# A change to a kernel

A Trainium2 kernel in raw Bass. Each change is traced through the code before it is run; then its result is given, and at the end why.

## The inputs

From the reference program:

~~~python
D_MODEL = 1024
BATCH = 1
SEQ = 256
DEPTH = 2
CHUNK = 64
Q_BLOCK = 128
N_MIXERS = 3
N_HEADS = 16
HEAD_DIM = D_MODEL // N_HEADS
INNER = N_HEADS * HEAD_DIM
IDX_HEADS = 8
IDX_DIM = 64
TOPK_MAX = 256
DIFF_HEADS = N_HEADS // 2
DIFF_DIM = HEAD_DIM
ROPE_THETA = 10000.0
LN_EPS = 1e-5
RMS_EPS = 1e-5
ALPHA = (2.0 * DEPTH) ** 0.25
BETA = (8.0 * DEPTH) ** -0.25
A_IN = 4 * INNER + IDX_HEADS * IDX_DIM + IDX_HEADS + IDX_DIM
B_IN = 4 * INNER
C_IN = 4 * INNER
N_MEM = 256
GRID_W = 64
EPS = 1e-6
FOURIER_GROUPS = 4
FOURIER_GROUP_DIM = D_MODEL // 8
FOURIER_WIDTH = FOURIER_GROUPS * FOURIER_GROUP_DIM
NA_HEADS = 4
NA_HEAD_DIM = D_MODEL // 8
NA_WIDTH = NA_HEADS * NA_HEAD_DIM
NA_KH = 8
NA_KW = 16
AB_IN_WIDTH = FOURIER_WIDTH + 3 * NA_WIDTH
AB_OUT_WIDTH = FOURIER_WIDTH + NA_WIDTH
CONV_WIDTH = 3
XA_HEADS = 4
XA_HEAD_DIM = D_MODEL // XA_HEADS
D_FF = 2 * D_MODEL
N_EVEN = (DEPTH + 1) // 2
N_ODD = DEPTH // 2
_drawn_inputs = setup_inputs
def setup_inputs(seed=0):
    out = dict(first_inputs(seed))
    for name, value in second_inputs(seed + 1).items():
        if name != "x":
            out[name + "_2"] = value
    return out
def setup_inputs(seed=0):
    import zlib
    import numpy as np
    out = dict(_drawn_inputs(seed))
    spreads = {}
    factors = {'rpb_2': 8.0, 'xa_norm_g_2': 3.354, 'ffn_conv_b_2': 3.534}
    for name, (base, spread) in spreads.items():
        noise = np.random.default_rng([zlib.crc32(name.encode()), seed]).standard_normal(out[name].shape)
        drawn = base * np.exp(spread * noise) if base else spread * noise
        out[name] = __import__('jax').numpy.asarray(drawn.astype(out[name].dtype))
    for name, factor in factors.items():
        out[name] = (out[name] * factor).astype(out[name].dtype)
    return out
~~~

## The kernel

This version passes the check below. Parts that the changes do not touch are left out, as marked.

~~~python
import math
from contextlib import ExitStack
import numpy as np
import concourse.bass as bass
from concourse import mybir
F32 = mybir.dt.float32
F32R = mybir.dt.float32r
ALU = mybir.AluOpType
ACT = mybir.ActivationFunctionType
P = 128
D = 1024
S = 256
KT = D // P
# ... lines 14 to 45 left out
def schedule():
    phases, at, count = {}, 0, {"act": 0, "dve": 0}
    order = []
    def add(name, chunks, reader, outs=None, deep=1, wide=False, apart=False):
        nonlocal at
        p = Phase()
        p.name, p.n0, p.n, p.deep, p.reader = name, at, chunks, deep, reader
        p.outs = outs if outs is not None else chunks // deep
        p.base = count[reader]
        p.end = p.base + p.outs
# ... lines 56 to 58 left out
        p.before = order[-2] if len(order) >= 2 else None
        p.pair = 0 if p.prev is None else p.prev.pair if p.prev.apart else 2 - p.prev.pair
# ... lines 61 to 67 left out
    add("va", 4, "act", wide=True)
    add("attA", 0, "dve", 8)
    add("oa", 4, "dve")
# ... lines 71 to 104 left out
PH, NCHUNK = schedule()
HALF = KT * P
# ... lines 107 to 118 left out
TOKBASE = bases(("qi", 1), ("qa", 2), ("ka", 2), ("va", 2), ("vb0", 1), ("vb1", 1), ("zf", 1), ("vn", 1), ("vx0", 2), ("vx1", 2), ("fd1", 2))
XBASE = bases(*[(u, 4) for u in ("first", "B", "mix0", "xa0", "ffn0", "mix1", "xa1", "ffn1")])
GBASE = bases(("A", 8), ("B", 8), ("ffn0", 8), ("conv", 4), ("ffn1", 8))
YBASE = bases(("A", 8), ("B", 8), ("F", 4), ("N", 4), ("X0", 4), ("ffn0", 8), ("conv", 4), ("X1", 4), ("ffn1", 8))
UBASE = bases(("A", 16), ("N", 4), ("X0", 4), ("X1", 4))
OBASE = bases(("A", 16), ("B", 16), ("F", 4), ("N", 4), ("X0", 4), ("X1", 4))
# ... lines 125 to 131 left out
def build(nc, w, xt, memt, vecs, cst, wkw, dft, rpb, gain, out):
    ctx = ExitStack()
    with ctx:
# ... lines 135 to 139 left out
        wh = sb("wh", [P, 2, 2, HALF], F32R)
        wl = sb("wl", [P, 2, 2, HALF], F32R)
        h = sb("h", [P, KT, S])
        xx = sb("xx", [P, 2, KT, S], F32R)
        yy = sb("yy", [P, 2, 2 * KT, S], F32R)
        xh, xl = [xx[:, q, :, :] for q in range(2)]
        yh, yl = [yy[:, q, :, :] for q in range(2)]
        qz = sb("qz", [P, NH, S])
        kt = sb("kt", [P, KT, S])
        v = sb("v", [P, 2, D])
        gt = sb("gt", [P, KT, S])
# ... lines 151 to 171 left out
        bank = [banks[:, i, :] for i in range(8)]
        k_scratch = nc.dram_tensor("k_scratch", [2, P, KT * S], F32, kind="Internal").ap()
        m_scratch = nc.dram_tensor("m_scratch", [2, P, KT * S], F32, kind="Internal").ap()
# ... lines 175 to 183 left out
        def b3(i):
            return bank[i][:, :].rearrange("p (a b) -> p a b", a=2)
# ... lines 186 to 190 left out
        KIW = HD + IH
        kiw = v[:, :, :].rearrange("p a b -> p (a b)")[:, 0:KT * KIW].rearrange("p (k n) -> p k n", k=KT)
# ... lines 193 to 206 left out
        out_tok = kt[:, :, :].rearrange("p a b -> p (a b)").rearrange("p (t n) -> p t n", t=2)
        gain_row = gflat[:, 0:D]
        m_raw = v[:, :, :].rearrange("p a b -> p (a b)").rearrange("p (k s) -> p k s", k=KT)
        FULL = (slice(0, S), slice(S, 2 * S))
        NEAR = (slice(0, P), slice(P, P + S))
        score, selneg = wk(8), wk(9)
        def rows(name):
            return NEAR if name == "A" else FULL
        def depth(name):
            return (3, 4, 5) if name == "A" else (2, 2, 3)
# ... lines 217 to 222 stand in the diff
        fourth = [qz[:, 8 + 2 * i:10 + 2 * i, :].rearrange("p a b -> p (a b)") for i in range(2)]
        def turned(name, a):
            if name == "A":
                return (wk(4), wk(5), fourth[0], fourth[1])[a % 4]
            return wk(4 + a % 2)
        def turned_kept(name):
            return 4 if name == "A" else 2
        def z_kept(a):
            return (wk(2), wk(3), wk(6), wk(7), third[0])[a % 5]
        def z_args(a):
            return (wk(8), wk(9), third[1], fourth[0])[a % 4]
        def logit_bank(name, a):
# ... lines 235 to 242 stand in the diff
            q = p.pair ^ 2 * (o % 2)
            return banks[:, q:q + 2, 0:S], banks[:, q:q + 2, S:2 * S]
        cpad = [work[:, 516 * i:516 * i + 516].rearrange("p (a b) -> p a b", a=2) for i in range(2)]
        raw_full = [sem(f"raw_full{i}") for i in range(RAW_SLOTS)]
        first_half = sem("first_half")
        x_in = [sem(f"x_in{i}") for i in range(2)]
        const_in, kiw_in = sem("const_in"), sem("kiw_in")
        mem_in, m_saved, m_back = sem("mem_in"), sem("m_saved"), sem("m_back")
        k_saved, k_back = sem("k_saved"), sem("k_back")
        rpb_in, dft_in, stored = sem("rpb_in"), sem("dft_in"), sem("stored")
        hi_ready, lo_ready = sem("hi_ready"), sem("lo_ready")
        w_used, tok_full = sem("w_used"), sem("tok_full")
        act_evac, dve_evac = sem("act_evac"), sem("dve_evac")
        evac = {"act": act_evac, "dve": dve_evac}
# ... lines 257 to 266 left out
        y_hi, g_lo, gated_b = sem("y_hi"), sem("g_lo"), sem("gated_b")
# ... lines 268 to 292 left out
        def _(sp):
            def load(n, slot):
                sp.dma_start(raw[:, slot, :, :], w[n]).then_inc(raw_full[slot], 16)
# ... lines 296 to 308 left out
            with sp.Fori(1, 1 + rest // RAW_SLOTS) as i:
                for c in range(RAW_SLOTS):
                    sp.wait_ge(lo_ready, 2 * RAW_SLOTS * i - 2 * RAW_SLOTS + 2 * c + 2)
# ... lines 312 to 314 left out
            for n in range(NCHUNK - rest % RAW_SLOTS, NCHUNK):
                sp.wait_ge(lo_ready, 2 * (n - RAW_SLOTS) + 2)
                load(n, n % RAW_SLOTS)
            for t in range(2):
                for b, done in enumerate((fin_act, fin_dve)):
                    sp.wait_ge(done, t + 1)
                    cols = slice(2 * CW * b, 2 * CW * b + 2 * CW)
                    sp.dma_start(out[:, t, cols], out_tok[:, t, cols]).then_inc(stored, 16)
            sp.wait_ge(stored, 64)
            sp.wait_ge(m_saved, 32)
            sp.wait_ge(k_saved, 32)
        @block.tensor
        def _(pe):
            def enter(p):
                if p.prev is not None and p.prev.apart:
# ... lines 330 to 339 stand in the diff
                        apart = p.apart and not (last and p.deep > 1 and c >= p.deep)
                        n = per * i + (p.n0 + c)
                        slot = (p.n0 + c) % 2
                        o, eighths = place(p, c) if first else (c // p.deep, c % p.deep)
                        b = b3(p.pair + o)
                        if p.apart:
                            b = banks[:, p.pair ^ 2 * o:, :]
                            if first and o and eighths == 0:
                                pe.wait_ge(evac[p.prev.reader], p.prev.end)
                        k0 = eighths * KT
                        early = ready if o == 0 else None
                        if eighths == 0 and not first:
                            pe.wait_ge(evac[p.reader], 2 * i + (p.base + o - 1))
                        def product(k, q, j):
                            kk, part = tile0 + k0 + k, slice(j * P, j * P + P)
                            o_, w_ = (oh, oh, ol)[q], (wh, wl, wh)[q]
                            weights = w_[:, slot, j, k * P:k * P + P]
                            both_open = p.deep > 1 or ready is not None and c == 0
                            if p.apart:
                                at = slice(S, 2 * S) if q == 2 and apart else slice(0, S)
                                return pe.matmul(b[:, j, at], weights, o_[:, kk, :], start=k0 + k == 0 and q == 0,
                                                 stop=k0 + k == KT * p.deep - 1 and q == 2, skip_group_check=True)
                            return pe.matmul(b[:, j, :], weights, o_[:, kk, :],
                                             start=k0 + k == 0 and q == 0 and (j == 0 or not both_open),
                                             stop=k0 + k == KT * p.deep - 1 and q == 2, skip_group_check=both_open)
                        def apart_product(k, j):
                            pe.matmul(b[:, j, :], wh[:, slot, j, k * P:k * P + P], operand[:, :, tile0 + k0 + k, :],
                                      start=k0 + k == 0, stop=False, skip_group_check=True)
                            return pe.matmul(b[:, j, 0:S], wl[:, slot, j, k * P:k * P + P], oh[:, tile0 + k0 + k, :],
                                             start=False, stop=k0 + k == KT * p.deep - 1, skip_group_check=True)
                        def split_wait(j):
                            pe.wait_ge(lo_ready, 2 * n + (j + 1))
                        def steps(j, tiles):
                            if early:
                                for k in tiles:
# ... lines 375 to 377 left out
                                        product(k, q, j)
                            for k in tiles:
                                if early and j == 0:
                                    pe.wait_ge(*early(k0 + k)[1])
                                if apart and not early:
                                    mm = apart_product(k, j)
                                else:
                                    for q in range(2 if early else 0, 3):
                                        mm = product(k, q, j)
                                if k == KT - 1:
                                    mm.then_inc(w_used, 1)
# ... lines 389 to 395 stand in the diff
                                    steps(j, tiles)
                        else:
                            for j in range(2):
                                split_wait(j)
                                steps(j, range(KT))
                rounds = p.n // per
                if p.apart:
                    round_(0, True)
                    if rounds > 2:
                        with pe.Fori(1, rounds - 1) as i:
                            round_(i, False, {}, None)
                    if rounds > 1:
                        round_(rounds - 1, False, hooks, None, last=True)
                elif hooks or p.base < 2:
                    once = rounds if rounds < 3 else 1 + max(c for c, _, _ in hooks) // per
                    for i in range(once):
                        round_(i, i == 0)
                    if once < rounds:
                        with pe.Fori(once, rounds) as i:
                            round_(i, False, {})
                elif rounds == 1:
                    round_(0, True)
                else:
                    with pe.Fori(0, rounds) as i:
                        round_(i, False)
            def project_tokens(name, oh, ol, ready=None, hooks={}, tile0=0, order=(0, 1, 2)):
                p = PH[name]
                enter(p)
                for c in range(p.n):
                    n = p.n0 + c
                    slot = n % 2
                    for half in range(2):
                        early = ready is not None and c < 2
                        if early:
                            hi_, lo_ = ready(4 * c + 2 * half)
                            pe.wait_ge(*hi_)
                            pe.wait_ge(hi_ready, 2 * n + half + 1)
                        else:
                            pe.wait_ge(lo_ready, 2 * n + half + 1)
                        def product(t, e, q, last):
                            k = 4 * (c % 2) + 2 * half + e
                            mm = pe.matmul(bank[p.pair + t][:, :], (oh, oh, ol)[q][:, tile0 + k, t * P:t * P + P],
                                           (wh, wl, wh)[q][:, slot, half, e * 2 * CW:(e + 1) * 2 * CW],
                                           start=k == 0 and q == 0, stop=k == KT - 1 and last, skip_group_check=True)
                            if last and e == 1:
                                if t == 1:
                                    mm.then_inc(w_used, 1)
                                elif half == 1 and c % 2 == 1:
                                    mm.then_inc(tok_full, 1)
# ... lines 445 to 447 left out
                        if early:
                            for q in order:
                                if q == 1:
                                    pe.wait_ge(lo_ready, 2 * n + half + 1)
# ... lines 452 to 456 left out
                        for t in range(2):
# ... lines 458 to 462 left out
                            if (c, half, t) in hooks:
                                hooks[c, half, t]()
            def turn_stream(t):
                if t:
                    pe.wait_ge(h_kept, t)
                else:
                    pe.wait_ge(t_evac, UBASE["X1"] + 4)
                    pe.wait_ge(dve_evac, PH["ox1"].end)
                for k in range(KT):
                    at = P * (k % 4)
                    mm = pe.transpose(bank[6 + k // 4][:, at:at + P], h[:, k, t * P:t * P + P], ident)
                mm.then_inc(h_turned, 1)
            def project_last(ready):
                p = PH["fd1"]
                enter(p)
                for c in range(p.n):
                    n, block, at = p.n0 + c, c // 4, c % 4
                    slot = n % 2
                    if c == 4:
                        pe.wait_ge(evac[p.prev.reader], p.prev.end)
                    for half in range(2):
                        pe.wait_ge(lo_ready, 2 * n + half + 1)
                        for t in range(2):
                            for e in range(2):
                                k = 4 * at + 2 * half + e
                                if block == 0 and t == 0 and e == 0:
                                    for which in ready(k):
                                        pe.wait_ge(*which)
                                for q in range(3):
                                    mm = pe.matmul(bank[(p.pair ^ 2 * block) + t][:, :],
                                                   (yh, yh, yl)[q][:, k, t * P:t * P + P],
                                                   (wh, wl, wh)[q][:, slot, half, e * 2 * CW:(e + 1) * 2 * CW],
                                                   start=k == 0 and q == 0, stop=k == 2 * KT - 1 and q == 2,
                                                   skip_group_check=True)
                            if t == 1:
                                mm.then_inc(w_used, 1)
                            elif half == 1 and at == 3:
                                mm.then_inc(tok_full, 1)
            def stats(name):
                pe.wait_ge(acc_done, ACC[name] + 4)
                for t in range(2):
                    mm = pe.matmul(bank[4][:, t:t + 1], acc[:, t * P:t * P + P], ones[:, 0:1], start=True, stop=True)
                mm.then_inc(st_full, 1)
# ... lines 506 to 514 left out
            def y_ready(key, low, base, tiles):
                return lambda k: ((y_hi, YBASE[key] + k // tiles + 1), (low, base + k // tiles + 1))
# ... lines 517 to 519 left out
            def scores(name, a):
                u = UBASE[name] + a
                if a >= 2:
                    pe.wait_ge(s_read, 2 * (u - 1))
                if name[0] == "X":
                    pe.wait_ge(dve_evac, PH["qx" + name[1]].base + a + 1)
                for t in range(2):
                    part = slice(t * P, t * P + P)
                    if name == "N":
                        ops = [(qz[:, a, part], kt[:, a, :])]
                    else:
                        ops = [(qz[:, 2 * a + j, part], kt[:, 2 * a + j, :]) for j in range(2)]
                    for j, (l, r) in enumerate(ops):
                        mm = pe.matmul(bank[4 + a % 2][:, rows(name)[t]], l, r, start=(j == 0), stop=(j == len(ops) - 1))
# ... lines 534 to 545 stand in the diff
                        mm = pe.matmul(logit_bank("A", a)[:, NEAR[t]], qz[r, a // 2, t * P:t * P + P],
                                       kt[r, a // 2, 0:S if t else P], start=True, stop=True)
                        if t == 1:
                            mm.then_inc(s_full, 1)
            def turn_probs(name, a):
                u = UBASE[name] + a
                pe.wait_ge(p_ready, 2 * u + 2)
                if a >= 2:
                    pe.wait_ge(t_evac, u - 1)
                pr = probs(name, a)
                near = name == "A"
                for s in range(2):
                    for t in range(s if near else 0, 2):
                        at = 2 * P * s + P * (t - s if near else t)
                        key = rows(name)[t].start + P * s
                        mm = pe.transpose(bank[6 + a % 2][:, at:at + P], pr[:, key:key + P], ident)
                mm.then_inc(t_full, 1)
            def soft_attention(name, heads, value_ops, group, p, values_in):
# ... lines 564 to 566 left out
                def values(a):
# ... lines 568 to 572 left out
                    for o, sl in value_ops(a, p.pair + g % 2):
                        pe.matmul(o, v[:, 0, sl], wk(4 + a % 2)[:, 0:S], start=True, stop=False)
                        mm = pe.matmul(o, v[:, 1, sl], wk(4 + a % 2)[:, S:2 * S], start=False, stop=True)
                    mm.then_inc(o_full, 1)
                def value_pair(a):
                    pe.wait_ge(t_evac, u0 + a + 2)
                    g = a // 2
                    if g >= 2:
                        pe.wait_ge(dve_evac, p.base + g - 1)
                    b = bank[p.pair + g % 2]
                    for late in range(2):
                        for head in (a, a + 1):
                            r, cols, pr = slice(HD * (head % 2), HD * (head % 2) + HD), slice(HD * head, HD * head + HD), turned(name, head)
                            if late:
                                pe.matmul(b[r, P:S], v[:, 1, cols], pr[:, S:S + P], start=False, stop=True).then_inc(o_full, 1)
                            else:
                                pe.matmul(b[r, 0:S], v[:, 0, cols], pr[:, 0:S], start=True, stop=False)
# ... lines 590 to 595 stand in the diff
                            pe.wait_ge(act_evac, PH[values_in].end)
                            pe.wait_ge(s_read, 2 * (u0 + 3) + 2)
                            enter(p)
                        if t % 2 and t + 1 < heads:
                            score_pair(t + 1, t + 2)
                        if t % 2 == 0:
                            value_pair(t - sums - 1)
                    return
                for t in range(2, heads + sums):
                    if t < heads:
                        scores(name, t)
                    if turns <= t < heads + turns:
                        turn(t - turns)
                    if t == sums:
                        enter(p)
                        pe.wait_ge(act_evac, PH[values_in].end)
# ... lines 612 to 620 left out
            def indexer_keys(t, ks):
                pe.wait_ge(kiw_in, 16)
                for k in ks:
                    mm = pe.matmul(bank[4][:, KIW * t:KIW * t + KIW], h[:, k, t * P:t * P + P], kiw[:, k, :],
                                   start=(k == 0), stop=(k == KT - 1))
                if t == 1 and k == KT - 1:
                    mm.then_inc(kiw_full, 1)
            def turn_unit(u):
# ... lines 629 to 632 left out
                for m in range(4):
                    at = S * (m % 2) + P * t
                    mm = pe.transpose(bank[6 + m // 2][:, at:at + P], wk(2 + u % 2)[:, m * P:m * P + P], ident)
                mm.then_inc(rope_turned, 1)
            def turn_keys():
                pe.wait_ge(rope_done, 3)
                for t in range(2):
                    mm = pe.transpose(bank[5][:, t * P:t * P + P], wk(2)[:, t * P:t * P + P], ident)
                mm.then_inc(rope_turned, 1)
            def indexer_heads(a):
# ... lines 643 to 647 left out
                for t in range(2):
                    for head in (a, a + 1):
                        r = slice(HD * (head % 2), HD * (head % 2) + HD)
                        mm = pe.matmul(bank[4 + head % 2][:, NEAR[t]], qi[r, a // 2, t * P:t * P + P], ki[r, 0:S if t else P],
                                       start=True, stop=True)
                        if t == 1:
                            mm.then_inc(is_full, 1)
# ... lines 655 to 660 left out
            project_tokens("qi", xh, xl, x_ready("first"), order=(0, 2, 1),
                           hooks={(1, i // 2, i % 2): then((indexer_keys, i // 2, half_k[i % 2])) for i in range(4)})
            project_tokens("qa", xh, xl, hooks={
# ... lines 664 to 666 left out
            project_tokens("ka", xh, xl, hooks={
# ... lines 668 to 671 left out
            project("ga", xx, hooks={(1, 0, 2): then((turn_unit, 8)), (1, 1, 3): then((turn_unit, 9)),
                                         (2, 1, 3): lambda: stats("mem")})
            def first_scores():
                pe.wait_ge(rope_kept, 6)
                pe.wait_ge(rb_ready, RBS["mem"] + 1)
                score_pair(0, 1)
            def second_scores():
                pe.wait_ge(act_evac, PH["ga"].end)
                score_pair(2, 3)
            project_tokens("va", xh, xl, hooks={
# ... lines 682 to 688 stand in the diff
            tri = c_("tri")
            LATE = slice(P, S)
            def z_scores(*heads):
                if heads[0] % 4 == 0:
                    pe.wait_ge(act_evac, PH["qkb"].base + heads[0] // 2 + 2)
                if heads[0] >= 2:
                    pe.wait_ge(z_neg, heads[-1] - 1)
                for late in range(2):
                    for a in heads:
                        b, r = logit_bank("B", a), slice(HD * (a % 2), HD * (a % 2) + HD)
# ... lines 699 to 704 left out
            def z_sums(a):
# ... lines 706 to 714 left out
                if a < IN_PARTS:
                    for q in range(2):
                        pe.matmul(b[:, 0:S + P], tri_r[:, :], sp_parts[:, a % 2, q, :], start=q == 0, stop=False,
                                  skip_group_check=True)
                    for q in range(2):
                        mm = pe.matmul(b[:, P:S], ones_r[:, :], sp_parts[:, a % 2, q, S:S + P], start=False, stop=q == 1,
                                       skip_group_check=True)
                else:
                    pe.matmul(b[:, 0:S + P], tri, sp_[:, 0:S + P], start=True, stop=False, skip_group_check=True)
                    mm = pe.matmul(b[:, P:S], ones[:, :], sp_[:, S:S + P], start=False, stop=True, skip_group_check=True)
                mm.then_inc(c_full, 1)
            def z_values(a):
                if a in (0, 8):
                    pe.wait_ge(act_evac, PH["vb1" if a else "vb0"].end)
# ... lines 729 to 732 left out
                b = bank[pb.pair + g % 2]
                for part in range(3):
                    for head in (a, a + 1):
# ... lines 736 to 738 left out
                        elif part == 1:
# ... lines 740 to 743 left out
            hooks = {(2, 0, 7): lambda: z_scores(0, 1)}
            for t in range(B_EARLY):
                c, j = divmod(FIRST_HALF + t, 2)
                if t % 2:
                    late = divmod(FIRST_HALF + t + 1, 2)
                    hooks[late + (0,)] = lambda t=t: z_scores(t + 1, t + 2)
                if t >= 2:
                    hooks[c, j, 4] = lambda t=t: z_sums(t - 2)
                if t >= 6 and t % 2 == 0:
                    hooks[c, j, 2] = lambda t=t: z_values(t - 6)
            assert B_EARLY % 2 and FIRST_HALF + B_EARLY == 2 * PH["qkb"].n
            project("qkb", xx, hooks=hooks)
            hooks = {}
            for t in range(B_EARLY, B_LOOP):
                at = divmod(t - B_EARLY, 2)
                if t % 2:
                    hooks[at + (0,)] = lambda t=t: z_scores(t + 1, t + 2)
                elif t - 6 < NH // 2:
                    hooks[at + (0,)] = lambda t=t: z_values(t - 6)
                hooks[at + (1,)] = lambda t=t: z_sums(t - 2)
            project_tokens("vb1", xh, xl, hooks=hooks)
# ... lines 765 to 771 left out
            project("ob", yy, y_ready("B", g_lo, GBASE["B"], 1))
            project("kx1", yy, tile0=KT, hooks=layer_norm_hooks("1"))
            project_tokens("zf", xh, xl, x_ready("mix0"), {(0, 1, 1): lambda: stats("mix0"), (1, 1, 0): lambda: bcast("mix0")})
            project("qn", xx)
            project("kn", xx)
            project_tokens("vn", xh, xl)
            pe.wait_ge(dve_evac, PH["kn"].end)
            for a in range(2):
                scores("N", a)
            pe.wait_ge(act_evac, PH["zf"].end)
            pe.wait_ge(dft_in, 16)
            pf = PH["fourier"]
            enter(pf)
            def f_tokens(g):
                if g >= 2:
                    pe.wait_ge(f_copied, g - 1)
                for t in range(2):
                    mm = pe.matmul(bank[6 + g % 2][:, 0:S], u_tok[:, t, g * P:g * P + P], dft_s[:, t, :],
                                   start=(t == 0), stop=(t == 1))
                mm.then_inc(f_full, 1)
            def f_channels(g):
# ... lines 793 to 795 left out
                b = bank[pf.pair + g % 2]
# ... lines 797 to 806 left out
            project("oab", yy, mixer_ready)
            for l in "01":
                if l == "1":
                    project("cb", xx, x_ready("mix1"), hooks=norm_hooks("mix1"))
                    project("cc", xx)
                    project("cu", xx)
                    pe.wait_ge(m_back, 32)
                project_tokens("vx" + l, yh, yl, tile0=KT)
                if l == "1":
                    project("oc", yy, y_ready("conv", g_lo, GBASE["conv"], 2))
# ... lines 817 to 821 left out
                project("qx" + l, xx, x_ready("xa" + l),
                        hooks={**norm_hooks("xa" + l), (2, 1, 3): lambda: first_scores(0),
                               (3, 1, 3): lambda: first_scores(1)})
                pa = PH["attX" + l]
                soft_attention("X" + l, 4,
                               lambda a, b: [(b3(b)[:, j, :], slice(CW * a + P * j, CW * a + P * j + P)) for j in range(2)],
                               1, pa, "vx" + l)
                project("ox" + l, yy, y_ready("X" + l, dve_evac, pa.base, 2))
                project("fu" + l, xx, x_ready("ffn" + l), hooks=norm_hooks("ffn" + l))
                if l == "0":
                    project("fg0", xx)
                    project("fd0", yy, y_ready("ffn0", g_lo, GBASE["ffn0"], 2))
                else:
                    project("fg1", xx, hooks={(0, 1, 2): lambda: turn_stream(0), (1, 1, 2): lambda: turn_stream(1)})
                    project_last(y_ready("ffn1", g_lo, GBASE["ffn1"], 2))
        @block.scalar
        def _(act):
            chain = Chain(act, chain_act)
            def hi(h_):
# ... lines 841 to 845 left out
                elif j == 0 or h_ == 1:
                    act.wait_ge(raw_full[n % RAW_SLOTS], 16 * (n // RAW_SLOTS + 1))
                if h_ >= 4:
                    act.wait_ge(w_used, h_ - 3)
                act.activation(wh[:, n % 2, j, :], raw[:, n % RAW_SLOTS, j, :], ACT.Copy).then_inc(hi_ready, 1)
            def chunks(name, evacuate=None, split=0, last=None, hold=False, skip=0, between={}, low=None):
                p = PH[name]
                for c in range(p.n):
                    n = p.n0 + c
# ... lines 855 to 861 left out
                    if low is not None:
                        act.wait_ge(w_used, 2 * n + 2)
                        act.activation(low[:, 2 * c:2 * c + 2, :], apart(p, c)[1], ACT.Copy).then_inc(low_out, 1)
                    if p.wide and evacuate is not None:
                        if c % 2 and c // 2 >= skip:
                            for t in range(2):
                                if t == 0:
                                    act.wait_ge(tok_full, TOKBASE[name] + c // 2 + 1)
                                else:
                                    act.wait_ge(w_used, 2 * n + 2)
                                evacuate(c // 2, t, bank[p.pair + t][:, :])
                    elif c % p.deep == p.deep - 1 and evacuate is not None:
                        if p.reader == "act":
                            act.wait_ge(w_used, 2 * n + 2)
                        evacuate(c // p.deep, b3(p.pair + c // p.deep % 2))
            def rope_raw(u, t, b):
                if u >= 2:
                    act.wait_ge(rope_done, unit_done(u - 2))
                act.activation(wk(4 + u % 2), b, ACT.Copy).then_inc(act_evac, 1)
            def rope_keep(turned, dst):
                act.wait_ge(rope_turned, turned)
                for i in range(2):
                    ins = act.activation(dst[:, 2 * i:2 * i + 2, :], b3(6 + i), ACT.Copy)
# ... lines 885 to 897 left out
            def residual(name, stat, gain, split=0):
                p = PH[name]
                for c in range(p.n):
                    n = p.n0 + c
# ... lines 902 to 921 left out
            def exponentials(name, t):
                u = UBASE[name] + t
                held = 5 if name == "A" else 3
# ... lines 925 to 931 left out
            def turned_out(name, a):
# ... lines 933 to 935 left out
                n = 3 * P if name == "A" else 4 * P
                act.activation(turned(name, a)[:, 0:n], bank[6 + a % 2][:, 0:n], ACT.Copy).then_inc(t_evac, 1)
            def soft_attention(name, heads, high, lag, start=1):
                copies = depth(name)[1]
                for t in range(start, heads + lag):
                    if copies <= t < heads + copies:
                        turned_out(name, t - copies)
                    if t < heads:
                        exponentials(name, t)
                    high(t)
                hi(2 * PH["att" + name].n0 + 2)
# ... lines 947 to 983 left out
            def v_copy(c, t, b):
                act.activation(v[:, t, columns(c)], b, ACT.Copy).then_inc(act_evac, 1)
            def k_copy(c, b):
                act.activation(kt[:, 2 * c:2 * c + 2, :], b, ACT.Copy).then_inc(act_evac, 1)
            def gate(c, b):
                act.activation(gt[:, 2 * c:2 * c + 2, :], b, ACT.Silu).then_inc(act_evac, 1)
            def ga(c, b):
                gate(c, b)
                for m in (2 * c, 2 * c + 1):
                    ins = act.activation(yh[:, KT + m, :], m_raw[:, m, :], ACT.Copy, scale=vc("mem", m))
# ... lines 994 to 996 left out
            def va(c, t, b):
# ... lines 998 to 1003 left out
            chunks("va", va, hold=True, between={
                (0, 1): lambda: spread("mem", rb_m), (1, 1): lambda: exponentials("A", 0),
                (2, 0): lambda: exponentials("A", 1), (2, 1): lambda: exponentials("A", 2),
                (3, 0): lambda: exponentials("A", 3), (3, 1): lambda: (exponentials("A", 4), turned_out("A", 0))})
            soft_attention("A", NH, lambda t: None, 7, start=EARLY)
            act.wait_ge(m_lo, 4)
            act.dma_start(m_scratch[0], yh[:, KT:, :].bitcast(F32).rearrange("p k s -> p (k s)")).then_inc(m_saved, 16)
            act.dma_start(m_scratch[1], yl[:, KT:, :].bitcast(F32).rearrange("p k s -> p (k s)")).then_inc(m_saved, 16)
            chunks("oa")
            def layer_norm(l, filler, gain, stat):
                p = PH[filler]
                for c in range(p.n):
                    n = p.n0 + c
# ... lines 1017 to 1029 left out
            def shifted(l, tiles, gain, stat):
                i = int(l)
                for m in tiles:
# ... lines 1033 to 1040 left out
            def saving(l, evacuate):
                def f(c, *where):
                    evacuate(c, *where)
                    if c == 0 and where[:-1] != (0,):
                        act.wait_ge(dve_evac, PH["kx" + l].end)
                        act.dma_start(k_scratch[int(l)], kt[:, :, :].rearrange("p k s -> p (k s)")).then_inc(k_saved, 16)
                return f
            def q_scaled(c, b):
                act.activation(qz[:, 2 * c:2 * c + 2, :], b, ACT.Copy, scale=HD ** -0.5).then_inc(act_evac, 1)
# ... lines 1050 to 1053 left out
            def keys_out():
                act.wait_ge(dve_evac, PH["kx0"].end)
# ... lines 1056 to 1099 left out
            hi(2 * PH["turnB"].n0 + 2)
# ... lines 1101 to 1105 left out
            def scaled_tokens(dst):
                def f(c, t, b):
                    act.wait_ge(st_pow, POW["mix0"] + 1)
                    act.activation(dst[:, t, columns(c)], b, ACT.Copy, scale=rt[:, t:t + 1]).then_inc(act_evac, 1)
                return f
            def memory_values(c, t, b):
                act.activation(v[:, t, columns(c)], b, ACT.Copy, scale=rt_m[:, t:t + 1]).then_inc(act_evac, 1)
# ... lines 1113 to 1121 left out
            for g in range(6):
# ... lines 1123 to 1127 left out
                if 1 <= g < 5:
# ... lines 1129 to 1132 left out
                    act.activation(f_sums(a), bank[pf.pair + a % 2][:, 0:S], ACT.Copy).then_inc(f_mixed, 1)
# ... lines 1134 to 1137 left out
            def plain_high(name, heads, tiles, first):
                p = PH["att" + name]
                def f(t):
                    if t >= 4:
                        a = t - 4
                        act.wait_ge(o_full, OBASE[name] + a + 1)
                        act.activation(yh[:, first + tiles * a:first + tiles * a + tiles, :],
                                       b3(p.pair + a % 2)[:, 0:tiles, :], ACT.Copy).then_inc(y_hi, 1)
# ... lines 1146 to 1154 left out
            def last():
                p = PH["fd1"]
                for c in range(p.n):
                    for j in range(2):
                        if 2 * c + j >= 2:
                            hi(2 * (p.n0 + c) + 3 + j)
# ... lines 1161 to 1170 left out
            def products(key, name, l=None, meanwhile=None):
                p = PH[name]
                taps, tiles = ("fconv" + l, 16) if l else ("conv_c", 8)
                def centre(c):
# ... lines 1175 to 1181 left out
                    for j in range(2):
                        m = 2 * c + j
                        if l:
                            ins = act.activation(cv[:, j, :], cp[:, j, 1:S + 1], ACT.Identity, scale=vc(taps, tiles + m),
                                                 bias=vc("fbias" + l, m))
                        else:
                            ins = act.activation(cv[:, j, :], cp[:, j, 1:S + 1], ACT.Copy, scale=vc(taps, tiles + m))
# ... lines 1189 to 1199 left out
                for c in range(p.n + 1):
                    n = p.n0 + c
# ... lines 1202 to 1218 left out
                if not l:
                    hi(2 * (p.n0 + p.n) + 6)
                high(p.n - 1)
            for l in "01":
                if l == "1":
                    fd = PH["fd0"]
                    act.wait_ge(w_used, 2 * (fd.n0 + fd.n))
                    act.wait_ge(m_saved, 32)
                    for part, y_ in enumerate((yh, yl)):
                        act.dma_start(y_[:, KT:, :].bitcast(F32).rearrange("p k s -> p (k s)"),
# ... lines 1229 to 1232 left out
                    def first_memory_values():
                        for t in range(2):
                            if t == 0:
                                act.wait_ge(tok_full, TOKBASE["vx1"] + 1)
                            else:
                                act.wait_ge(w_used, 2 * (PH["vx1"].n0 + 1) + 2)
                            memory_values(0, t, bank[PH["vx1"].pair + t][:, :])
# ... lines 1240 to 1257 left out
        def _(dve):
# ... lines 1259 to 1264 left out
            def lo(h_):
# ... lines 1266 to 1269 left out
                dve.tensor_tensor(wl[:, n % 2, j, :], raw[:, n % RAW_SLOTS, j, :],
                                  wh[:, n % 2, j, :].bitcast(F32), ALU.subtract).then_inc(lo_ready, 1)
            def chunks(name, evacuate=None, between=None, split=0, middle=None, hold=False, after=None, ahead=None):
                p = PH[name]
                for c in range(p.n):
                    n = p.n0 + c
# ... lines 1276 to 1284 left out
                    if c % p.deep == p.deep - 1 and evacuate is not None:
                        dve.wait_ge(w_used, 2 * n + 2)
                        evacuate(c // p.deep, apart(p, c) if p.apart else b3(p.pair + c // p.deep % 2))
                    if between is not None:
                        between(c)
            def rotated(src, dst, cos, sin, heads, done):
                if done:
                    dve.wait_ge(rope_done, done)
                a, b = [wk(i)[:, 0:heads * HD].rearrange("p (h i) -> p h i", i=HD) for i in range(2)]
# ... lines 1294 to 1298 left out
            def rotate(u):
                if u == 0:
                    dve.wait_ge(const_in, 32)
                dve.wait_ge(act_evac, u + 1)
# ... lines 1303 to 1342 left out
            def residual(name, use, gain, alpha=None, split=0):
                p = PH[name]
                for c in range(p.n):
                    n = p.n0 + c
# ... lines 1347 to 1351 left out
                    if complete(p, c):
                        o = place(p, c)[0]
                        dve.wait_ge(w_used, 2 * n + 2)
                        hc, b = h[:, 2 * o:2 * o + 2, :], b3(p.pair + o % 2)
# ... lines 1356 to 1360 left out
                        elif alpha is None:
                            dve.tensor_tensor(hc, b, hc, ALU.add).then_inc(dve_evac, 1)
                        else:
                            hf = hc.rearrange("p a b -> p (a b)")
                            dve.scalar_tensor_tensor(hf, hf, alpha, bank[p.pair + o % 2][:, :], ALU.mult,
# ... lines 1366 to 1386 left out
            def soft_attention(name, heads, bias, scale, extra, lag, start=2, done=1):
                for t in range(start, heads + lag):
                    if t < heads:
                        logits(name, t, bias(t), scale)
                    if name == "A":
                        if t < heads + 2:
                            normalise(name, t - 2)
                    elif done < t < heads + 1:
                        normalise(name, t - 1)
                    extra(t)
                lo(2 * PH["att" + name].n0 + 2)
            def gated(key, p, lag):
                def f(t):
                    if t >= lag and (t - lag) % 2 == 0 and (t - lag) // 2 < 8:
                        g = (t - lag) // 2
                        dve.wait_ge(o_full, OBASE[key] + 2 * g + 2)
                        if g >= 2:
                            dve.wait_ge(g_lo, GBASE[key] + g - 1)
                        if key == "B":
                            dve.wait_ge(gated_b, g // 2 + 1)
                        dve.tensor_tensor(wk(10 + g % 2)[:, 0:S], bank[p.pair + g % 2][:, 0:S], gt[:, g, :],
                                          ALU.mult).then_inc(dve_evac, 1)
                return f
            def plain_low(name, tiles, first):
                p = PH["att" + name]
                def f(t):
                    if t >= 4:
                        a = t - 4
                        m = slice(first + tiles * a, first + tiles * a + tiles)
                        dve.wait_ge(y_hi, YBASE[name] + a + 1)
                        dve.tensor_tensor(yl[:, m, :], b3(p.pair + a % 2)[:, 0:tiles, :], yh[:, m, :].bitcast(F32),
# ... lines 1418 to 1454 left out
            def memory_low(c):
                dve.wait_ge(m_hi, c + 1)
                for m in (2 * c, 2 * c + 1):
                    ins = dve.scalar_tensor_tensor(yl[:, KT + m, :], m_raw[:, m, :], vc("mem", m),
                                                   yh[:, KT + m, :].bitcast(F32), ALU.mult, ALU.subtract)
# ... lines 1460 to 1462 left out
            def a_logits(t):
                logits("A", t, selneg, HD ** -0.5)
            def a_normal(t):
                normalise("A", t)
# ... lines 1467 to 1470 left out
            chunks("va", hold=True, after=in_order({
# ... lines 1472 to 1474 left out
            soft_attention("A", NH, lambda a: selneg, HD ** -0.5, gated("A", PH["attA"], 7), 7, start=EARLY + 1)
            def layer_norm(l, filler, use, gain):
                i = int(l)
                p = PH[filler]
                for c in range(p.n):
                    n = p.n0 + c
# ... lines 1481 to 1484 left out
                    if c == 2:
                        dve.wait_ge(bc_full, POW["var" + l] + 1)
                        for m in range(KT):
# ... lines 1488 to 1503 left out
                    dve.wait_ge(w_used, 2 * n + 2)
                    dve.tensor_tensor(kt[:, 2 * c:2 * c + 2, :], b3(p.pair + c % 2),
                                      rb_m[:, :].unsqueeze(1).broadcast_to([P, 2, S]), ALU.mult).then_inc(dve_evac, 1)
            residual("oa", None, None, ALPHA)
# ... lines 1508 to 1550 left out
            lo(2 * PH["turnB"].n0 + 2)
# ... lines 1552 to 1569 left out
            lo(2 * PH["zf"].n0 + 3)
# ... lines 1571 to 1596 left out
            soft_attention("N", 4, lambda a: nabias_of(a), NA_SCALE, plain_low("N", 1, 4), 4, done=2)
            residual("oab", "xa0", "xa0")
            def convolution(key, c, taps, tiles):
# ... lines 1600 to 1603 left out
                for j in range(2):
                    ins = dve.scalar_tensor_tensor(cv[:, j, :], cp[:, j, 2:S + 2], vc(taps, 2 * tiles + 2 * c + j),
                                                   cv[:, j, :], ALU.mult, ALU.add)
                ins.then_inc(cv_ready, 1)
            def last_product(key, c, ready, count, a):
                dve.wait_ge(ready, count)
                dve.wait_ge(pf_ready, CBASE[key] + c)
                dve.wait_ge(g_lo, GBASE[key] + c - 1)
                dve.tensor_tensor(wk3(7 + c % 2), a, qz[:, 2 * c:2 * c + 2, :], ALU.mult).then_inc(pf_ready, 1)
            def last_low(key, c):
                dve.wait_ge(y_hi, YBASE[key] + c + 1)
                dve.wait_ge(g_lo, GBASE[key] + c)
                dve.tensor_tensor(yl[:, 2 * c:2 * c + 2, :], wk3(7 + c % 2), yh[:, 2 * c:2 * c + 2, :].bitcast(F32),
                                  ALU.subtract).then_inc(g_lo, 1)
            def convolved(name, key, evacuate, taps, tiles):
                p = PH[name]
                for c in range(p.n):
                    n = p.n0 + c
                    lo(2 * n + 3)
                    if c >= 1:
                        convolution(key, c - 1, taps, tiles)
                    lo(2 * n + 4)
                    dve.wait_ge(w_used, 2 * n + 2)
                    evacuate(c, b3(p.pair + c % 2))
                if key == "conv":
                    lo(2 * (p.n0 + p.n) + 3)
                    lo(2 * (p.n0 + p.n) + 4)
                    convolution(key, p.n - 1, taps, tiles)
                    lo(2 * (p.n0 + p.n) + 5)
                else:
                    convolution(key, p.n - 1, taps, tiles)
                    lo(2 * (p.n0 + p.n) + 3)
                    last_low(key, p.n - 2)
                    last_product(key, p.n - 1, ge_ready, GEBASE[key] + p.n, wk3(5 + (p.n - 1) % 2))
                    lo(2 * (p.n0 + p.n) + 4)
                    last_low(key, p.n - 1)
            def last():
# ... lines 1641 to 1643 left out
                def add_up(b, t):
                    if t == 0:
                        dve.wait_ge(tok_full, TOKBASE["fd1"] + b + 1)
                    else:
                        dve.wait_ge(w_used, 2 * (p.n0 + 4 * b + 3) + 2)
                    dve.tensor_tensor(z_tok[:, t, cols(b)], bank[(p.pair ^ 2 * b) + t][:, :], z_tok[:, t, cols(b)],
# ... lines 1650 to 1723 left out
        def _(pool):
# ... lines 1725 to 1753 left out
            def gated_parts(key, g):
# ... lines 1755 to 1757 left out
                pool.tensor_tensor(yl[:, g, :], wk(10 + g % 2)[:, 0:S], yh[:, g, :].bitcast(F32),
                                   ALU.subtract).then_inc(g_lo, 1)
            def product(key, c, a, b):
                if c >= 2:
                    pool.wait_ge(g_lo, GBASE[key] + c - 1)
                pool.tensor_tensor(wk3(7 + c % 2), a, b, ALU.mult).then_inc(pf_ready, 1)
            def product_low(key, c):
                pool.wait_ge(y_hi, YBASE[key] + c + 1)
                pool.tensor_tensor(yl[:, 2 * c:2 * c + 2, :], wk3(7 + c % 2), yh[:, 2 * c:2 * c + 2, :].bitcast(F32),
                                   ALU.subtract).then_inc(g_lo, 1)
# ... lines 1768 to 1843 left out
    before = np.concatenate([p[:, None] < s[None, :], p[:, None] < p[None, :]], 1)
# ... lines 1845 to 1927 left out
~~~

## The check

Each version is built for the chip and then run in the instruction-level simulator with its race detector on. The run must end, and the outputs must be finite and agree with the reference within bounds. A version can fail by a data race, a semaphore race, a deadlock, NaN or inf, wrong values, a read of memory that it has not written, or a refusal by the build. The simulator fills memory that was never written with NaN and refuses most reads of bytes that still belong to an earlier tile.

## Change 1, to the kernel above

~~~diff
--- before.py
+++ after.py
@@ -217,6 +217,7 @@
         def probs(name, a):
             return wk((2, 3, 6, 7, 8)[a % 5] if name == "A" else (2, 3, 6)[a % 3])
         EARLY = 5
+        OA_FROM, OA_TILES = 9, 6
         FIRST_HALF, B_EARLY, B_LOOP = 5, 11, 15
         IN_PARTS = 13
         third = [qz[:, 12 + 2 * i:14 + 2 * i, :].rearrange("p a b -> p (a b)") for i in range(2)]
@@ -235,8 +236,8 @@
             if name == "A":
                 if a in (2, 3):
                     return bank[PH["attA"].pair + a % 2]
-                if a >= 8 and a % 4 < 2:
-                    return bank[PH["va"].pair + a % 2]
+                if a >= 6:
+                    return (bank[4], bank[5], bank[PH["va"].pair + 1])[a % 3]
                 return bank[4 + a % 2]
             return bank[4 + a % 2]
         def apart(p, o):
@@ -330,10 +331,28 @@
                     pe.wait_ge(evac[p.prev.reader], p.prev.end - 1)
                 elif p.before is not None:
                     pe.wait_ge(evac[p.before.reader], p.before.end)
-            def project(name, operand, ready=None, hooks={}, tile0=0):
+            def first_tiles(name, operand, ready, tiles, halves=(0, 1)):
                 p = PH[name]
                 oh, ol = [operand[:, q, :, :] for q in range(2)]
-                enter(p)
+                slot, b = p.n0 % 2, b3(p.pair)
+                for k in tiles:
+                    for j in halves:
+                        if k == 0:
+                            pe.wait_ge(lo_ready, 2 * p.n0 + j + 1)
+                        if j == 0:
+                            for which in ready(k):
+                                pe.wait_ge(*which)
+                        for q in range(3):
+                            mm = pe.matmul(b[:, j, :], (wh, wl, wh)[q][:, slot, j, k * P:k * P + P], (oh, oh, ol)[q][:, k, :],
+                                           start=k == 0 and q == 0 and j == 0, stop=k == KT - 1 and q == 2,
+                                           skip_group_check=True)
+                        if k == KT - 1:
+                            mm.then_inc(w_used, 1)
+            def project(name, operand, ready=None, hooks={}, tile0=0, done=0):
+                p = PH[name]
+                oh, ol = [operand[:, q, :, :] for q in range(2)]
+                if not done:
+                    enter(p)
                 per = 2 * p.deep
                 def round_(i, first, hooks=hooks, ready=ready, last=False):
                     for c in range(per):
@@ -389,7 +408,7 @@
                                 if hooks and (per * i + c, j, k) in hooks:
                                     hooks[per * i + c, j, k]()
                         if early:
-                            for tiles in (range(KT - 2), range(KT - 2, KT)):
+                            for tiles in ((range(done, KT),) if done else (range(KT - 2), range(KT - 2, KT))):
                                 for j in range(2):
                                     if tiles[0] == 0:
                                         split_wait(j)
@@ -534,12 +553,12 @@
                 mm.then_inc(s_full, 1)
             def score_pair(*heads):
                 u = UBASE["A"] + heads[-1]
-                if heads[0] >= 10 or heads[0] == 4:
+                if heads[0] == 8:
+                    pe.wait_ge(act_evac, PH["va"].end)
+                if heads[0] == 4:
                     pe.wait_ge(s_read, 2 * (u - 3))
-                elif heads[0] == 6:
+                elif heads[0] >= 6:
                     pe.wait_ge(s_read, 2 * (u - 1))
-                elif heads[0] == 8:
-                    pe.wait_ge(act_evac, PH["va"].end)
                 for t in range(2):
                     for a in heads:
                         r = slice(HD * (a % 2), HD * (a % 2) + HD)
@@ -590,6 +609,10 @@
                 turns, _, sums = depth(name)
                 if name == "A":
                     for t in range(EARLY, heads + sums):
+                        if t >= OA_FROM and (t - OA_FROM) // 2 < OA_TILES:
+                            if t == OA_FROM:
+                                pe.wait_ge(act_evac, PH["va"].end)
+                            first_tiles("oa", yy, y_ready("A", g_lo, GBASE["A"], 1), [(t - OA_FROM) // 2], [(t - OA_FROM) % 2])
                         if t < heads + turns:
                             turn(t - turns)
                         if t == EARLY + 1:
@@ -682,7 +705,7 @@
                 (0, 0, 1): lambda: bcast("mem"), (0, 1, 1): first_scores, (1, 0, 1): second_scores, (2, 0, 1): lambda: score_pair(4, 5),
                 (3, 0, 0): lambda: turn_probs("A", 0), (3, 1, 0): lambda: turn_probs("A", 1)})
             soft_attention("A", NH, None, 2, PH["attA"], "va")
-            project("oa", yy, y_ready("A", g_lo, GBASE["A"], 1))
+            project("oa", yy, y_ready("A", g_lo, GBASE["A"], 1), done=OA_TILES)
             pe.wait_ge(m_lo, 4)
             project("kx0", yy, tile0=KT, hooks=layer_norm_hooks("0"))
             project("gb", xx, x_ready("B"))
~~~

### Trace

**Step 1. The hunks.**
- `OA_FROM, OA_TILES = 9, 6`: new constants.
- `logit_bank`: A heads from 6 up rotate over bank 4, bank 5 and `PH["va"].pair + 1`.
- `first_tiles` is new: it multiplies chunk `p.n0` of a phase into `b3(p.pair)`, reading `wh`, `wl`, `yh`, `yl` and waiting on `lo_ready`, `y_hi`, `g_lo`.
- `project` gains `done`. A non-zero value skips `enter(p)`.
- The early tile ranges become `(range(done, KT),)` when `done` is set.
- `score_pair`: changed waits on `s_read` and `act_evac`.
- `soft_attention`, A branch: calls `first_tiles("oa", ...)` from t=9.
- `project("oa", ..., done=OA_TILES)`.

**Step 2. Logit banks.** Let v1 be `PH["va"].pair + 1`. Heads 4 and 5 use banks 4 and 5. Heads 6 to 15 then use 4, 5, v1, 4, 5, v1, 4, 5, v1, 4. `score_pair(6, 7)` waits for `s_read` at 2*(UBASE+6), so heads 0 to 5 have been read. Pair (8,9) waits for heads through 7, and its banks v1 and 4 last held va output and head 6. Pair (10,11) waits through 9 and reuses 5 (head 7) and v1 (head 8). Pair (14,15) waits through 13 and reuses v1 (head 11) and 4 (head 12). Every reuse is covered, and `act_evac, PH["va"].end` covers the first use of v1.

**Step 3. Does the stricter `s_read` wait close a cycle?** At PE t=9, pair (10,11) needs the logits of head 9. DVE makes them at its t=9, before `gated` g=1. Head 9 was scored at PE t=7. Its probs slot 4 was last head 4's, turned at PE t=7. DVE t=7 needs `o_full` +2, from `value_pair(0)` at PE t=6. At t=13, pair (14,15) needs head 13, scored at t=11, whose slot 3 was head 8's, turned at t=11. No cycle appears in the printed lines.

**Step 4. `first_tiles` during attention.** The loop is `range(5, 21)`. Trips t=9 and t=10 do k=0 with j=0 and j=1. Trips 13 and 14 do k=2, and trips 19 and 20 do k=5. So six tiles are done for both halves. Tile k=2 at t=13 needs gated g=2, which DVE issues at its t=11 after `value_pair(4)` at PE t=10. Tile k=5 at t=19 needs g=5, DVE t=17, after `value_pair(10)` at PE t=16. These dependencies point backwards.

**Step 5. Bank and flags for these tiles.** `p.pair = 2 - p.prev.pair` makes the pair of `oa` equal that of `va`. Tiles go to its bank 0 and logits only to its bank 1. The values use the attA pair. At t=9 `act_evac, PH["va"].end` replaces the skipped `enter`. `start` is set once, at j=0, k=0, q=0. It clears the written bits of the whole 2 KiB bank, so half j=1 overwrites at first and adds later, as the Trainium skill's PSUM page describes for groups sharing a bank. Transposes and logits go to other banks, so nothing in between disturbs the bits.

**Step 6. Weights for chunk 0.** `attA` has no chunks, so its n0 is that of `oa`. The held conversion `hi(2 * PH["att" + name].n0 + 2)` belongs to the next chunk. Halves 2*n0 and 2*n0+1 come before it, so the `lo_ready` waits at k=0 can be met. `w_used` is not incremented by tiles 0 to 5. It comes once per half at k=7 in `project`, so counts are unchanged.

**Step 7. Which path does `project("oa")` take?** `p.n` is 4, `deep` 1 and `per` 2, so `rounds` is 2. Hooks are empty. `oa` is added without `apart`. `p.base` is at least the 8 outs of attA on "dve", so `hooks or p.base < 2` is false, and `rounds == 1` is false. The branch is `with pe.Fori(0, rounds) as i: round_(i, False)`. One traced body therefore serves both i=0 and i=1.

**Step 8. Does `done` apply only to chunk 0?** Inside `round_`, `early = ready if o == 0 else None`. For c=0, o is 0 whatever i is, and `ready` is the default closure. So the early branch runs for chunk 0 (i=0) and for chunk 2 (i=1). Before the change it covered all eight tiles, which was harmless for chunk 2. Now both run only `range(6, 8)`. At i=1, tiles 0 to 5 of chunk 2 are never multiplied, and `start=k0 + k == 0 ...` is never true. The two products land on chunk 0's sum in the same bank, because the written bits are still set. That gives finite but wrong values in output tiles 4 and 5 of `oa`.

**Step 9. Which waits vanish at i=1, c=0?** `if tiles[0] == 0: split_wait(j)` is false, since `tiles[0]` is 6. `first_tiles` waited only for chunk n0. Chunk n0+2 lives in slot 0 and needs conversions 2*n0+4 and 2*n0+5. The last `lo_ready` wait before it, for chunk n0+1, reaches only 2*n0+4, which covers indices through 2*n0+3. The remaining wait is `evac[p.reader], 2 * i + (p.base + o - 1)`, which is base+1: DVE has evacuated chunk 0.

**Step 10. Does that evacuation stand in for the missing wait?** The body of `residual` is partly left out. In the printed pattern of `convolved`, trip c does `lo(2n+3)`, `lo(2n+4)`, then evacuates. Under that order conversion 2*n0+4 precedes the evacuation, but 2*n0+5 belongs to the next trip. ACT writes `wh[:, 0, 1, :]` and DVE writes `wl[:, 0, 1, :]` for chunk n0+2 while PE reads both for j=1, k=6 and 7. In the other direction `w_used` only protects the previous contents. The early `y_hi` and `g_lo` waits are long met and say nothing about weights. Left-out lines 375 to 377 could hold a wait, but the printed code puts the weight wait in `split_wait`.

**Step 11. Weighing.** No deadlock shows, as `w_used` and `dve_evac` keep their counts. Two faults share one cause, the looped early branch: an unordered read of converted weights, and missing tiles with a missing `start`. The wrong sum is certain, but it is compared only after the run. The unordered access is met during the run by the race detector. The forecast is a data race on `wh`/`wl` slot 0, half 1, at the second trip of the `oa` loop, with wrong values as the alternative.

Verdict before the run: it fails with a data race (chance of passing: 3 in 100).

### Result

The version failed with a data race.

~~~text
RaceCondition: Single-core race (core 0)
READ(wh) without proper synchronization with prior op WRITE(wh) which is Activation instruction #147, but this READ is only synchronized with Activation instructions through #146.
Prior Instruction I-6550 : ACT Activation wait:S[w_used]>=38 out=[dt.float32r@wh_set+1024:[[4096, 128], [1, 1024]]] in=[dt.float32@raw_set+1024:[[8192, 128], [1, 1024]], 0, 1, 0] func=ActivationFunctionType.Copy  update:S[hi_ready]++1
Current Instruction I-1074 :  PE Matmult out=[dt.float32@banks_set+256:[[4096, 128], [1, 256]]] in=[dt.float32r@yy_set+1536:[[8192, 128], [1, 256]], dt.float32r@wh_set+1792:[[4096, 128], [1, 128]]] start_tensor_calc=False stop_tensor_calc=False tile_size=(128, 128) tile_position=(0, 0) 
~~~

## Trying a fix

Steps 8 to 10 found it. The conversion waiting for `w_used` >= 38 is `hi(41)`, chunk 20, half 1: ACT's write at `wh_set+1024`. PE's read at 1792, with `yy_set+1536`, is j=1, k=6 of `oa`'s second trip, with neither `split_wait` nor tiles 0 to 5.

~~~diff
--- before.py
+++ after.py
@@ -433,4 +433,8 @@
                         with pe.Fori(once, rounds) as i:
                             round_(i, False, {})
+                elif done:
+                    round_(0, False)
+                    for i in range(1, rounds):
+                        round_(i, False, ready=None)
                 elif rounds == 1:
                     round_(0, True)
~~~

Round 0 alone resumes at tile 6. Round 1 gets `ready=None`, so chunk 2 takes `split_wait` for each half, all eight tiles and its own `start`, which cures the race and the missing sums. Passing `False` to round 0 keeps the `dve_evac` wait before the second bank, which last held head 14's logits. `w_used` still rises once per half. The remaining risk is a hidden fault in the new logit rotation or after `oa`; the recounted waits cover the rotation. Chance of passing: 90 in 100.

The patched version passed the check.

The pass confirms that round 1, run without `ready`, is ordered and sums correctly, and that nothing hidden by the race, in the logit rotation or after `oa`, fails the check; the patched version was not run on a chip. The patch cures the fault. It gives up only the device loop for `oa`, now unrolled; the moved tiles stay. Only `oa` passes `done`, so no other printed call needs mending.

## Why change 1 failed

The rule is the message's: a read needs synchronisation with the prior write, and a semaphore wait gives it only for the counts that it reaches. PE's last weight wait before chunk 20 was `lo_ready` at 40, for chunk 19, which covers indices through 39. Before the change `range(KT - 2)` began at 0, so `split_wait(j)` was issued on each trip.

A chip would be harmed: the Trainium skill's architecture page says that engines synchronise only through semaphores, and tiles 0 to 5 of chunk 20 would be missing anyway.

The trace in hindsight. The forecast was right. Steps 8 and 9 decided it: the looped early branch serves chunk n0+2 and drops its weight wait. Step 9 took "slot 0" without deriving n0; the message bears it out. Step 10 rested on an order taken from `convolved` and on left-out lines 375 to 377; the result shows that no wait there covers half 1. That half 0 was ordered through the evacuation is likely, since the message names half 1. The second fault, the missing tiles of step 8, was not reached by a run; the patched version does not have it, because chunk n0+2 now gets all eight tiles.

To carry over. When part of one chunk's work is moved ahead of a loop, check that the shortened branch runs for that chunk alone, and that on every other trip the wait guarded by the first tile index, or another that covers the same writes, is still issued.
